# A change to a kernel

A Trainium2 kernel in Tile for eight cores. Each change is traced through the code before it is run; then its result is given, and at the end why.

## The inputs

From the reference program:

~~~python
D_MODEL = 2048
BATCH = 1
SEQ = 512
DEPTH = 1
MEM_LEN = 256
HEAD_DIM = 128
MOBA_HEADS = 8
MOBA_BLOCK = 256
MOBA_TOPK = 3
MOBA_Q_CHUNK = 16
DIL_CONFIGS = ((128, 1), (512, 4), (2048, 16))
DIL_HEADS_PER_GROUP = 4
MEM_HEADS = 4
MEM_HEAD_DIM = 256
ROPE_THETA = 10000.0
RMS_EPS = 1e-6
NEG = -1e30
N_BRANCH = 3
W_A = MOBA_HEADS * HEAD_DIM
W_B_QKV = len(DIL_CONFIGS) * DIL_HEADS_PER_GROUP * HEAD_DIM
W_B_OUT = DIL_HEADS_PER_GROUP * HEAD_DIM
W_M = MEM_HEADS * MEM_HEAD_DIM
IN_SPLITS = (W_A, W_A, W_A, W_A, W_B_QKV, W_B_QKV, W_B_QKV, W_B_OUT, W_M, W_M, N_BRANCH * D_MODEL)
IN_WIDTH = sum(IN_SPLITS)
kernel_name = "hybrid_moba_dilated_memory_gated"
_drawn_inputs = setup_float32
def setup_float32(seed: int = 0) -> dict:
    key = jax.random.key(0)
    ks = jax.random.split(key, 11)
    f32 = jnp.float32
    x = jax.random.normal(ks[0], (BATCH, SEQ, D_MODEL), f32)
    mem = jax.random.normal(ks[1], (BATCH, MEM_LEN, D_MODEL), f32)
    norm_in_g = 1.0 + 0.05 * jax.random.normal(ks[2], (DEPTH, D_MODEL), f32)
    norm_mem_g = 1.0 + 0.05 * jax.random.normal(ks[3], (D_MODEL,), f32)
    w_in = jax.random.normal(ks[4], (DEPTH, D_MODEL, IN_WIDTH), f32) * D_MODEL ** -0.5
    w_mem_kv = jax.random.normal(ks[5], (DEPTH, D_MODEL, 2 * W_M), f32) * D_MODEL ** -0.5
    w_proj_a = jax.random.normal(ks[6], (DEPTH, W_A, D_MODEL), f32) * W_A ** -0.5
    w_proj_b = jax.random.normal(ks[7], (DEPTH, W_B_OUT, D_MODEL), f32) * W_B_OUT ** -0.5
    w_proj_m = jax.random.normal(ks[8], (DEPTH, W_M, D_MODEL), f32) * W_M ** -0.5
    w_out = jax.random.normal(ks[9], (DEPTH, D_MODEL, D_MODEL), f32) * D_MODEL ** -0.5
    norm_final_g = 1.0 + 0.05 * jax.random.normal(ks[10], (D_MODEL,), f32)
    return {"x": x, "mem": mem, "norm_in_g": norm_in_g, "norm_mem_g": norm_mem_g,
            "w_in": w_in, "w_mem_kv": w_mem_kv, "w_proj_a": w_proj_a, "w_proj_b": w_proj_b,
            "w_proj_m": w_proj_m, "w_out": w_out, "norm_final_g": norm_final_g}
def setup_float32(seed=0):
    import zlib
    import numpy as np
    out = dict(_drawn_inputs(seed))
    spreads = {}
    factors = {'norm_in_g': 7.58, 'norm_mem_g': 8.0}
    for name, (base, spread) in spreads.items():
        noise = np.random.default_rng([zlib.crc32(name.encode()), seed]).standard_normal(out[name].shape)
        drawn = base * np.exp(spread * noise) if base else spread * noise
        out[name] = __import__('jax').numpy.asarray(drawn.astype(out[name].dtype))
    for name, factor in factors.items():
        out[name] = (out[name] * factor).astype(out[name].dtype)
    return out
def setup_inputs():
    return {k: jnp.asarray(v).astype(jnp.bfloat16) for k, v in setup_float32(0).items()}
~~~

## The kernel

This version passes the check below.

~~~python
import numpy as np
import ml_dtypes
from concourse import bass, mybir
BF, F16, F32 = mybir.dt.bfloat16, mybir.dt.float16, mybir.dt.float32
AF = mybir.ActivationFunctionType
OP = mybir.AluOpType
AX = mybir.AxisListType
ALL8 = ("core_a", "core_b", "hbm")
P = 128
NK = 16
D = 2048
EPS = 1e-6
NEG = -1e30
QA, KA, VA, ZA, QB, KB, VB, ZB, QM, ZM, GT = (
    0, 1024, 2048, 3072, 4096, 5632, 7168, 8704, 9216, 10240, 11264)
def input_shard_spec():
    return {
        "w_proj_a": (None, None, ALL8),
        "w_proj_b": (None, None, ALL8),
        "w_proj_m": (None, None, ALL8),
        "w_out": (None, None, ALL8),
        "w_mem_kv": (None, None, ALL8),
        "norm_final_g": (ALL8,),
    }
def _tables():
    pos = np.arange(512)
    seq = 2 * (pos % 256) + pos // 256
    half = 64
    inv = (np.float32(10000.0) ** (-np.arange(half, dtype=np.float32) / np.float32(half))).astype(np.float32)
    ang = (seq.astype(np.float32)[:, None] * inv[None, :]).astype(np.float32)
    cos = np.cos(ang).astype(np.float32).T
    sin = np.sin(ang).astype(np.float32).T
    rope = np.concatenate([np.concatenate([cos, cos], 0), np.concatenate([sin, sin], 0)], 1)
    perm = np.zeros((P, P), np.float32)
    for m in range(64):
        perm[m + 64, m] = -1.0
        perm[m, m + 64] = 1.0
    ident = np.eye(P, dtype=np.float32)
    s_q = seq.reshape(4, P)
    mask_a = np.zeros((P, 4, 512), np.float32)
    for qt in range(4):
        mask_a[:, qt, :] = np.where(seq[None, :] <= s_q[qt][:, None], 0.0, NEG)
    mask_b = np.zeros((2, P, 1536), np.float32)
    for par in range(2):
        own = 2 * np.arange(256) + par
        for t in range(2):
            sq = own[t * P:(t + 1) * P][:, None]
            allk = seq if t else np.concatenate([seq[0:128], seq[256:384]])
            ownk = own[: (t + 1) * P]
            parts = []
            for keys, win, dil in ((allk, 128, 1), (ownk, 512, 4), (ownk, 2048, 16)):
                dl = sq - keys[None, :]
                parts.append(np.where((dl >= 0) & (dl % dil == 0) & (dl <= win), 0.0, NEG))
            full = np.concatenate(parts, 1)
            if t == 0:
                mask_b[par, :, 0:512] = full
            else:
                mask_b[par, :, 512:1536] = full
    bf = ml_dtypes.bfloat16
    return (rope.astype(np.float16), perm.astype(np.float16), ident,
            mask_a.reshape(P, 2048).astype(bf), mask_b.reshape(2 * P, 1536).astype(bf))
def kernel(tc, ins, outs):
    nc = tc.nc
    out = outs[0][0]
    x, mem, w = ins["x"][0], ins["mem"][0], ins["w_in"][0]
    rope_np, perm_np, ident_np, mask_a_np, mask_b_np = _tables()
    rope_d = nc.inline_tensor(rope_np, name="rope_tab")
    perm_d = nc.inline_tensor(perm_np, name="perm_tab")
    ma_d = nc.inline_tensor(mask_a_np, name="mask_a_tab")
    mb_d = nc.inline_tensor(mask_b_np, name="mask_b_tab")
    pid = nc.sync.partition_id()
    vpid = nc.vector.partition_id()
    vpar, vpair = vpid % 2, vpid // 2
    par = pid % 2
    pair = pid // 2
    c128 = lambda base: bass.ds(base + pid * P, P)
    h128 = lambda base: bass.ds(base + pair * P, P)
    groups = [list(range(8))]
    RW = 272
    with (
        tc.sbuf_pool(name="one", bufs=1) as one,
        tc.sbuf_pool(name="wp", bufs=8) as wpool,
        tc.sbuf_pool(name="wk", bufs=2) as wk,
        tc.psum_pool(name="ps", bufs=1) as ps,
    ):
        def acc(n=512):
            return ps.tile([P, n], F32, name="acc", tag="acc", bufs=6)
        def tp(shape, dt):
            return ps.tile(shape, dt, name="tp", tag="tp", bufs=2)
        gmat = one.tile([32, P], BF, name="gmat")
        nc.scalar.dma_start(out=gmat[0:16, :], in_=ins["norm_in_g"][0].rearrange("(k p) -> k p", p=P))
        nc.scalar.dma_start(out=gmat[16:32, :], in_=ins["norm_mem_g"][:].rearrange("(k p) -> k p", p=P))
        xs = one.tile([P, 4, D], BF, name="xs", tag="xs")
        wg = one.tile([P, NK, 2, 256], BF, name="wg", tag="wg")
        xv = x.rearrange("(ih p two) d -> p two ih d", two=2, p=P)
        wv = w.rearrange("(k p) c -> p k c", p=P)
        def load_x(pr, k0, k1):
            nc.sync.dma_start(out=xs[:, 2 * pr:2 * pr + 2, k0 * P:k1 * P], in_=xv[:, pr, :, k0 * P:k1 * P])
        def load_wg(k0, k1):
            for i, br in ((0, 0), (1, 2)):
                nc.sync.dma_start(out=wg[:, k0:k1, i, :], in_=wv[:, k0:k1, bass.ds(GT + br * D + pid * 256, 256)])
        load_x(0, 0, 8)
        load_x(0, 8, 12)
        load_x(0, 12, 16)
        load_wg(0, 2)
        load_wg(2, 4)
        load_wg(4, 8)
        load_x(1, 0, 8)
        load_wg(8, 12)
        load_x(1, 8, 16)
        load_wg(12, 16)
        ms = one.tile([P, 2, D], BF, name="ms", tag="ms")
        nc.sync.dma_start(out=ms[:], in_=mem.rearrange("(t p) d -> p t d", p=P))
        def load_w(src, sl, wide=False):
            n = 256 if wide else P
            t = wpool.tile([P, NK, n], BF, name="w2" if wide else "w", tag="w2" if wide else "w", bufs=2 if wide else 9)
            nc.sync.dma_start(out=t[:], in_=src[:, :, sl])
            return t
        def load_at(dst, sl):
            nc.sync.dma_start(out=dst, in_=wv[:, :, sl])
            return dst
        kvv = ins["w_mem_kv"][0].rearrange("(k p) c -> p k c", p=P)
        ropeo = one.tile([P, 512], F16, name="ropeo")
        for i in range(2):
            nc.sync.dma_start(out=ropeo[:, i * 256:(i + 1) * 256],
                              in_=rope_d[:, bass.ds(i * 512 + par * 256, 256)])
        perm = one.tile([P, P], F16, name="perm")
        nc.sync.dma_start(out=perm[:], in_=perm_d[:, :])
        w_kb0 = load_w(wv, h128(KB))
        w_vb0 = load_w(wv, h128(VB))
        w_mkv = load_w(kvv, slice(0, 256), True)
        w_qm = load_w(wv, bass.ds(QM + pair * 256, 256), True)
        rope_t = one.tile([P, 1024], F16, name="rope", tag="u10")
        nc.sync.dma_start(out=rope_t[:], in_=rope_d[:, :])
        w_ka = load_w(wv, c128(KA))
        w_qa = load_w(wv, c128(QA))
        wx = one.tile([P, NK, 512], BF, name="wx", tag="xs")
        w_zm = load_at(wx[:, :, 0:256], bass.ds(ZM + pair * 256, 256))
        w_va = load_at(wx[:, :, 256:384], c128(VA))
        maska = one.tile([P, 4, 512], BF, name="maska", tag="u11")
        nc.sync.dma_start(out=maska[:], in_=ma_d[:, :].rearrange("p (q s) -> p q s", q=4))
        w_za = load_at(wx[:, :, 384:512], c128(ZA))
        w_kb1 = load_w(wv, h128(KB + 512))
        w_kb2 = load_w(wv, h128(KB + 1024))
        w_vb1 = load_w(wv, h128(VB + 512))
        w_vb2 = load_w(wv, h128(VB + 1024))
        w_qb = [load_w(wv, h128(QB + g * 512)) for g in range(3)]
        maskb = one.tile([P, 1536], BF, name="maskb")
        nc.sync.dma_start(out=maskb[:], in_=mb_d[bass.ds(par * P, P), :])
        w_zb = load_w(wv, h128(ZB))
        wlate = one.tile([P, 32, 256], BF, name="wlate", tag="wg")
        wpa, wpm, wo = wlate[:, 0:8], wlate[:, 8:16], wlate[:, 16:32]
        wpb = one.tile([P, 4, 256], BF, name="wpb")
        wgb = load_w(wv, bass.ds(GT + D + pid * 256, 256), True)
        for dst, nm in ((wpm, "w_proj_m"), (wpa, "w_proj_a"), (wpb[:], "w_proj_b"), (wo, "w_out")):
            nc.sync.dma_start(out=dst, in_=ins[nm][0].rearrange("(k p) c -> p k c", p=P))
        gf = one.tile([P, 256], BF, name="gf")
        nc.sync.dma_start(out=gf[:], in_=ins["norm_final_g"][:].unsqueeze(0).broadcast_to([P, 256]))
        xres = one.tile([P, 4, 256], BF, name="xres")
        for pr in range(2):
            nc.sync.dma_start(out=xres[:, 2 * pr:2 * pr + 2, :], in_=xv[:, pr, :, bass.ds(pid * 256, 256)])
        onh = one.tile([P, P], F16, name="onh")
        nc.gpsimd.memset(onh[:], 1.0)
        mhalf = one.tile([P, 4], F32, name="mhalf")
        nc.gpsimd.memset(mhalf[:], -0.5)
        idh = one.tile([P, P], F16, name="idh")
        nc.gpsimd.affine_select(out=idh[:], in_=onh[:], pattern=[[1, P]], compare_op=OP.is_equal, fill=0.0,
                                base=0, channel_multiplier=-1)
        gps = tp([P, 32], F32)
        nc.tensor.matmul(gps[:], lhsT=gmat[:], rhs=idh[0:32, 0:32], start=True, stop=True)
        gcol = one.tile([P, 32], F32, name="gcol")
        nc.scalar.copy(out=gcol[:], in_=gps[:])
        def rstd_of(ssum, n):
            v = wk.tile([P, n], F32, name="rsv", tag="rsv")
            nc.vector.tensor_scalar(out=v[:], in0=ssum, scalar1=1.0 / D, scalar2=EPS, op0=OP.mult, op1=OP.add)
            r = wk.tile([P, n], F32, name="rsr", tag="rsr")
            nc.gpsimd.tensor_tensor(out=r[:], in0=v[:], in1=mhalf[:, 0:n], op=OP.pow)
            return r
        hT = one.tile([P, NK, 512], F16, name="hT", tag="hT")
        hO = one.tile([P, NK, 256], F16, name="hO")
        ssx = one.tile([P, 4, 4], F32, name="ssx")
        mT = one.tile([P, NK, 256], F16, name="mT", tag="mT")
        xn16 = xs[:].bitcast(F16)
        mn = ms[:].bitcast(F16)
        gacc = [acc() for _ in range(4)]
        def square_sum(src, dst, act, n):
            junk = wk.tile([P, 1024], BF, name="junk", tag="pj")
            if act:
                nc.scalar.activation(out=junk[:, 0:n], in_=src, func=AF.Square, accum_out=dst)
            else:
                nc.vector.tensor_tensor_reduce(out=junk[:, 0:n], in0=src, in1=src, scale=1.0, scalar=0.0,
                                               op0=OP.mult, op1=OP.add, accum_out=dst)
        def row_stats(src, t0, ss):
            ch = ((0, 512), (512, 1024), (1024, 1536), (1536, 2048))
            for c, (lo, hi) in enumerate(ch):
                for t in range(2):
                    square_sum(src[:, t0 + t, lo:hi], ss[:, t, c:c + 1], t == 0, hi - lo)
            sr = wk.tile([P, 2], F32, name="sr", tag="sr")
            nc.vector.tensor_reduce(out=sr[:], in_=ss, axis=AX.X, op=OP.add)
            return rstd_of(sr[:], 2)
        def scale_rows(src, dst, t0, r, c):
            lo = c * 512
            for t in range(2):
                nc.vector.tensor_scalar(out=dst[:, t0 + t, lo:lo + 512], in0=src[:, t0 + t, lo:lo + 512],
                                        scalar1=r[:, t:t + 1], scalar2=None, op0=OP.mult)
        def to_T(src, t0, k, dst, g0, act=1):
            if (k // 2) % 2:
                t_ps = acc()[:].bitcast(F16)[:, 0:512].rearrange("p (a t q) -> p a t q", a=2, t=2)
            else:
                t_ps = tp([P, 2, 2, P], F16)[:]
            for kk in range(2):
                for t in range(2):
                    nc.tensor.transpose(t_ps[:, kk, t, :], src[:, t0 + t, (k + kk) * P:(k + kk + 1) * P], idh[:])
            for kk in range(2):
                i = t_ps[:, kk].rearrange("p t q -> p (t q)")
                if kk == act:
                    nc.scalar.mul(out=dst[:, k + kk, :], in_=i, mul=gcol[:, g0 + k + kk:g0 + k + kk + 1])
                else:
                    nc.vector.tensor_scalar(out=dst[:, k + kk, :], in0=i, scalar1=gcol[:, g0 + k + kk:g0 + k + kk + 1],
                                            scalar2=None, op0=OP.mult)
        def gates(h, k):
            for kk in (k, k + 1):
                for i in range(2):
                    for dt in range(2):
                        nc.tensor.matmul(gacc[i * 2 + dt][:, h * 256:(h + 1) * 256], lhsT=wg[:, kk, i, dt * P:(dt + 1) * P],
                                         rhs=hT[:, kk, h * 256:(h + 1) * 256], start=(kk == 0), stop=(kk == NK - 1))
        steps = [(h, k) for h in range(2) for k in range(0, NK, 2)]
        rx = {}
        def bring(i):
            h, k = steps[i]
            if k == 0:
                rx[h] = row_stats(xs, 2 * h, ssx[:, 2 * h:2 * h + 2, :])
            if k % 4 == 0:
                scale_rows(xs, xn16, 2 * h, rx[h], k // 4)
            to_T(xn16, 2 * h, k, hT[:, :, h * 256:(h + 1) * 256], 0)
        bring(0)
        bring(1)
        for i, (h, k) in enumerate(steps):
            if i + 2 < len(steps):
                bring(i + 2)
            gates(h, k)
        ssm = one.tile([P, 2, 4], F32, name="ssm")
        rm = row_stats(ms, 0, ssm[:])
        for c in range(4):
            scale_rows(ms, mn, 0, rm, c)
        for q in range(4):
            nc.vector.tensor_copy(out=hO[:, 4 * q:4 * q + 4, :], in_=hT[:, 4 * q:4 * q + 4, bass.ds(vpar * 256, 256)])
        tgt = one.tile([P, 3, 2, 512], F16, name="tgt")
        for j in range(4):
            nc.scalar.activation(out=tgt[:, 2 * (j // 2), j % 2, :], in_=gacc[j][:], func=AF.Tanh, scale=0.5)
        def proj(wt, rhs, n):
            a = acc()
            for k in range(NK):
                nc.tensor.matmul(a[:, 0:n], lhsT=wt[:, k, :], rhs=rhs[:, k, :], start=(k == 0), stop=(k == NK - 1))
            return a
        def proj_v(wts, lhs, ts):
            a = acc()
            n = len(wts) * P
            for i, t in enumerate(ts):
                for j, wt in enumerate(wts):
                    o = i * n + j * P
                    for k in range(NK):
                        nc.tensor.matmul(a[:, o:o + P], lhsT=lhs[:, k, t * P:(t + 1) * P], rhs=wt[:, k, :],
                                         start=(k == 0), stop=(k == NK - 1))
            return a
        def roped(a, n, cs, sn, dst):
            q16 = wk.tile([P, n], F16, name="q16", tag="q16")
            nc.scalar.copy(out=q16[:], in_=a[:, 0:n])
            rot = tp([P, n], F32)
            nc.tensor.matmul(rot[:], lhsT=perm[:], rhs=q16[:], start=True, stop=True)
            t1 = wk.tile([P, n], F16, name="t1", tag="t1")
            nc.vector.tensor_tensor(out=t1[:], in0=q16[:], in1=cs, op=OP.mult)
            t2 = wk.tile([P, n], F16, name="t2", tag="t2")
            nc.vector.tensor_tensor(out=t2[:], in0=rot[:], in1=sn, op=OP.mult)
            nc.vector.tensor_tensor(out=dst, in0=t1[:], in1=t2[:], op=OP.add)
        def silu2(a, n, dst):
            t = wk.tile([P, n], F16, name="zt", tag="zt")
            nc.scalar.activation(out=t[:], in_=a[:, 0:n], func=AF.Tanh, scale=0.5)
            nc.vector.scalar_tensor_tensor(out=dst, in0=t[:], scalar=1.0, in1=a[:, 0:n], op0=OP.add, op1=OP.mult)
        def softmax(sm, n, mx, sc):
            nb = wk.tile([P, 1], F32, name="nb", tag="nb", bufs=4)
            nc.vector.tensor_scalar(out=nb[:], in0=mx, scalar1=-sc, scalar2=None, op0=OP.mult)
            pr = wk.tile([P, n], F16, name="pr", tag="pj")
            l = wk.tile([P, 1], F32, name="l", tag="l", bufs=4)
            nc.scalar.activation(out=pr[:], in_=sm, func=AF.Exp, bias=nb[:], scale=sc, accum_out=l[:])
            rl = wk.tile([P, 1], F32, name="rl", tag="rl", bufs=4)
            nc.vector.reciprocal(out=rl[:], in_=l[:])
            nc.vector.tensor_scalar(out=pr[:], in0=pr[:], scalar1=rl[:], scalar2=None, op0=OP.mult)
            return pr
        def masked(sm, a, mask, mx):
            nc.vector.tensor_tensor_reduce(out=sm, in0=a, in1=mask, scale=1.0, scalar=-3e38,
                                           op0=OP.add, op1=OP.max, accum_out=mx)
        def transposed(pr, nblk, dst=None):
            if dst is None:
                pt = wk.tile([P, nblk, P], F16, name="pt", tag="pt")
                dst = pt[:]
            for g in range(0, nblk, 4):
                m = min(4, nblk - g)
                t_ps = tp([P, m, P], F16)
                for b in range(m):
                    nc.tensor.transpose(t_ps[:, b, :], pr[:, (g + b) * P:(g + b + 1) * P], idh[:])
                nc.vector.tensor_copy(out=dst[:, g:g + m, :], in_=t_ps[:])
            return dst
        sc = float(P) ** -0.5
        cosf, sinf = rope_t[:, 0:512], rope_t[:, 512:1024]
        coso, sino = ropeo[:, 0:256], ropeo[:, 256:512]
        mkva = one.tile([P, 8, 512], F16, name="mkva", tag="ms")
        kv0a = one.tile([P, 8, 512], F16, name="kv0a", tag="kv0a")
        with tc.collective(replica_groups=groups, shared_outs=[kv0a[:], mkva[:]], sems=2, stream="early") as cc:
            skv0 = one.tile([P, 512], F16, name="skv0")
            roped(proj(w_kb0, hO, 256), 256, coso, sino, skv0[:, 0:256])
            nc.scalar.copy(out=skv0[:, 256:512], in_=proj_v([w_vb0], hO, (0, 1))[:, 0:256])
            inc = cc.remote_dma_broadcast_einops(kv0a[:], skv0[:], remote_sem=cc.sems[0], repeat="R p c -> S p R c")
            cc.wait_inc(cc.sems[0], inc, acquire=[kv0a[:]])
            for k in range(0, NK, 2):
                to_T(mn, 0, k, mT, 16)
            smkv = one.tile([P, 512], F16, name="smkv")
            for et in range(2):
                nc.scalar.copy(out=smkv[:, et * 256:(et + 1) * 256], in_=proj(w_mkv[:, :, et * P:(et + 1) * P], mT, 256)[:, 0:256])
            inc = cc.remote_dma_broadcast_einops(mkva[:], smkv[:], remote_sem=cc.sems[1], repeat="R p c -> S p R c")
            cc.wait_inc(cc.sems[1], inc, acquire=[mkva[:]])
        qmT = one.tile([P, 2, 256], F16, name="qmT")
        for et in range(2):
            nc.scalar.copy(out=qmT[:, et, :], in_=proj(w_qm[:, :, et * P:(et + 1) * P], hO, 256)[:, 0:256])
        ka = one.tile([P, 512], F16, name="ka")
        roped(proj(w_ka, hT, 512), 512, cosf, sinf, ka[:])
        mk = one.tile([P, 2, 256], F16, name="mk")
        nc.vector.tensor_copy(out=mk[:].rearrange("p e m -> p (e m)"), in_=mkva[:, bass.ds(vpair, 1), :].rearrange("p o c -> p (o c)"))
        mvt = one.tile([P, 2, 256], F16, name="mvt")
        nc.vector.tensor_copy(out=mvt[:].rearrange("p e m -> p (e m)"), in_=mkva[:, bass.ds(vpair + 4, 1), :].rearrange("p o c -> p (o c)"))
        mv_ps = tp([P, 2, 2, P], F16)
        for mt in range(2):
            for et in range(2):
                nc.tensor.transpose(mv_ps[:, mt, et, :], mvt[:, et, mt * P:(mt + 1) * P], idh[:])
        mv = one.tile([P, 2, 256], F16, name="mv")
        nc.vector.tensor_copy(out=mv[:].rearrange("p t c -> p (t c)"), in_=mv_ps[:].rearrange("p t e c -> p (t e c)"))
        zmt = one.tile([P, 2, 256], F32, name="zmt", tag="u00")
        yM = one.tile([P, 8, 2, 256], BF, name="yM", tag="mT")
        yB = one.tile([P, 8, 256], BF, name="yB", tag="ms")
        kv0 = one.tile([P, 2, 512], F16, name="kv0")
        nc.vector.tensor_copy(out=kv0[:], in_=kv0a[:, bass.ds(vpair * 2, 2), :])
        yA = one.tile([P, 8, 512], BF, name="yA", tag="kv0a")
        mallt = one.tile([P, 4, 8, 256], BF, name="mallt", tag="xs")
        with tc.collective(replica_groups=groups, shared_outs=[yM[:], yB[:], yA[:], mallt[:]], sems=7, stream="mid") as cc:
            def gather(i, dst, src, pat):
                inc = cc.remote_dma_broadcast_einops(dst, src, remote_sem=cc.sems[i], repeat=pat)
                cc.wait_inc(cc.sems[i], inc, acquire=[dst])
            s_m = []
            for t in range(2):
                a = acc()
                for et in range(2):
                    nc.tensor.matmul(a[:, 0:256], lhsT=qmT[:, et, t * P:(t + 1) * P], rhs=mk[:, et, :],
                                     start=(et == 0), stop=(et == 1))
                s_m.append(a)
            qa = one.tile([P, 512], F16, name="qa")
            roped(proj(w_qa, hT, 512), 512, cosf, sinf, qa[:])
            for et in range(2):
                silu2(proj(w_zm[:, :, et * P:(et + 1) * P], hO, 256), 256, zmt[:, et, :])
            ptm = one.tile([P, 2, 2, P], F16, name="ptm")
            for t in range(2):
                mx = wk.tile([P, 1], F32, name="mx", tag="mx", bufs=4)
                nc.vector.tensor_reduce(out=mx[:], in_=s_m[t][:, 0:256], axis=AX.X, op=OP.max)
                pr = softmax(s_m[t][:, 0:256], 256, mx[:], 1.0 / 16.0)
                transposed(pr, 2, ptm[:, :, t, :])
            ym = one.tile([P, 2, 256], BF, name="ym")
            for et in range(2):
                a = acc()
                for mt in range(2):
                    nc.tensor.matmul(a[:, 0:256], lhsT=mv[:, mt, et * P:(et + 1) * P],
                                     rhs=ptm[:, mt, :, :].rearrange("p t q -> p (t q)"), start=(mt == 0), stop=(mt == 1))
                nc.vector.tensor_tensor(out=ym[:, et, :], in0=a[:, 0:256], in1=zmt[:, et, :], op=OP.mult)
            gather(0, yM[:], ym[:], "R p e q -> S p R e q")
            va = one.tile([P, 4, P], F16, name="va")
            nc.scalar.copy(out=va[:].rearrange("p t c -> p (t c)"), in_=proj_v([w_va], hT, range(4))[:])
            zat = one.tile([P, 512], F32, name="zat", tag="u01")
            yacc = acc()
            def a_scores(qt):
                full = qt % 2 == 1
                n = 512 if full else 256
                a = acc()
                if full:
                    rhs, mk_ = ka[:], maska[:, qt, :]
                else:
                    rhs = ka[:].rearrange("p (r i) -> p r i", r=2)[:, :, 0:P]
                    mk_ = maska[:, qt, :].rearrange("p (r i) -> p r i", r=2)[:, :, 0:P]
                av = a[:, 0:n] if full else a[:, 0:n].rearrange("p (r i) -> p r i", r=2)
                nc.tensor.matmul(av, lhsT=qa[:, qt * P:(qt + 1) * P], rhs=rhs, start=True, stop=True)
                sm = wk.tile([P, n], F32, name="sm", tag="sm")
                mx = wk.tile([P, 1], F32, name="mx", tag="mx", bufs=4)
                masked(sm[:] if full else sm[:].rearrange("p (r i) -> p r i", r=2), av, mk_, mx[:])
                return softmax(sm[:], n, mx[:], sc)
            def a_out(qt, pr):
                tiles = [0, 1, 2, 3] if qt % 2 else [0, 2]
                pt = transposed(pr, len(tiles))
                for b, vt in enumerate(tiles):
                    nc.tensor.matmul(yacc[:, qt * P:(qt + 1) * P], lhsT=va[:, vt, :], rhs=pt[:, b, :],
                                     start=(b == 0), stop=(b == len(tiles) - 1))
            prs = [a_scores(0), a_scores(1)]
            silu2(proj(w_za, hT, 512), 512, zat[:])
            a_out(0, prs[0])
            prs.append(a_scores(2))
            a_out(1, prs[1])
            prs.append(a_scores(3))
            kb1 = one.tile([P, 256], F16, name="kb1")
            roped(proj(w_kb1, hO, 256), 256, coso, sino, kb1[:])
            a_out(2, prs[2])
            kb2 = one.tile([P, 256], F16, name="kb2")
            roped(proj(w_kb2, hO, 256), 256, coso, sino, kb2[:])
            a_out(3, prs[3])
            ya = one.tile([P, 512], BF, name="ya")
            nc.vector.tensor_tensor(out=ya[:], in0=yacc[:], in1=zat[:], op=OP.mult)
            gather(1, yA[:], ya[:], "R p q -> S p R q")
            vg = one.tile([P, 2, 256], F16, name="vg")
            nc.scalar.copy(out=vg[:].rearrange("p t c -> p (t c)"), in_=proj_v([w_vb1, w_vb2], hO, (0, 1))[:])
            qb = [one.tile([P, 256], F16, name=f"qb{g}") for g in range(3)]
            for g in range(3):
                roped(proj(w_qb[g], hO, 256), 256, coso, sino, qb[g][:])
            kb0 = kv0[:, :, 0:256]
            vb0 = lambda r, ih: kv0[:, r, 256 + ih * P:256 + (ih + 1) * P]
            s0 = acc()
            nc.tensor.matmul(s0[:, 0:256].rearrange("p (r i) -> p r i", r=2), lhsT=qb[0][:, 0:P],
                             rhs=kb0[:, :, 0:P], start=True, stop=True)
            nc.tensor.matmul(s0[:, 256:384], lhsT=qb[1][:, 0:P], rhs=kb1[:, 0:P], start=True, stop=True)
            nc.tensor.matmul(s0[:, 384:512], lhsT=qb[2][:, 0:P], rhs=kb2[:, 0:P], start=True, stop=True)
            s1a, s1b = acc(), acc()
            nc.tensor.matmul(s1a[:].rearrange("p (r i) -> p r i", r=2), lhsT=qb[0][:, P:256], rhs=kb0, start=True, stop=True)
            nc.tensor.matmul(s1b[:, 0:256], lhsT=qb[1][:, P:256], rhs=kb1[:], start=True, stop=True)
            nc.tensor.matmul(s1b[:, 256:512], lhsT=qb[2][:, P:256], rhs=kb2[:], start=True, stop=True)
            sm0 = wk.tile([P, 512], F32, name="sm0", tag="sm")
            mx0 = wk.tile([P, 1], F32, name="mx", tag="mx", bufs=4)
            masked(sm0[:], s0[:], maskb[:, 0:512], mx0[:])
            pr0 = softmax(sm0[:], 512, mx0[:], sc)
            sm1 = wk.tile([P, 1024], F32, name="sm1", tag="sm")
            m2 = wk.tile([P, 2], F32, name="m2", tag="m2")
            masked(sm1[:, 0:512], s1a[:], maskb[:, 512:1024], m2[:, 0:1])
            masked(sm1[:, 512:1024], s1b[:], maskb[:, 1024:1536], m2[:, 1:2])
            mx1 = wk.tile([P, 1], F32, name="mx", tag="mx", bufs=4)
            nc.vector.tensor_tensor(out=mx1[:], in0=m2[:, 0:1], in1=m2[:, 1:2], op=OP.max)
            pr1 = softmax(sm1[:], 1024, mx1[:], sc)
            zbt = one.tile([P, 256], F32, name="zbt")
            silu2(proj(w_zb, hO, 256), 256, zbt[:])
            yb_ps = acc()
            def b_out(t, pr):
                if t == 0:
                    vts = [vb0(0, 0), vb0(1, 0), vg[:, 0, 0:P], vg[:, 0, P:]]
                else:
                    vts = [vb0(r, ih) for r in range(2) for ih in range(2)]
                    vts += [vg[:, 0, 0:P], vg[:, 1, 0:P], vg[:, 0, P:], vg[:, 1, P:]]
                pt = transposed(pr, len(vts))
                for b, vt in enumerate(vts):
                    nc.tensor.matmul(yb_ps[:, t * P:(t + 1) * P], lhsT=vt, rhs=pt[:, b, :],
                                     start=(b == 0), stop=(b == len(vts) - 1))
            def proj_am(hf, dt):
                a = acc()
                dsl = slice(dt * P, (dt + 1) * P)
                for j in range(8):
                    nc.tensor.matmul(a[:, 256:512], lhsT=wpm[:, j, dsl], rhs=yM[:, (j // 2) * 2 + hf, j % 2, :],
                                     start=(j == 0), stop=(j == 7))
                for j in range(8):
                    nc.tensor.matmul(a[:, 0:256], lhsT=wpa[:, j, dsl], rhs=yA[:, j, hf * 256:(hf + 1) * 256],
                                     start=(j == 0), stop=(j == 7))
                u = one.tile([P, 2, 256], F32, name=f"u{hf}{dt}", tag=f"u{hf}{dt}")
                for br, o in ((0, 0), (2, 1)):
                    nc.vector.scalar_tensor_tensor(out=u[:, o, :], in0=tgt[:, br, dt, hf * 256:(hf + 1) * 256], scalar=1.0,
                                                   in1=a[:, o * 256:(o + 1) * 256], op0=OP.add, op1=OP.mult)
                nc.gpsimd.tensor_tensor(out=u[:, 0, :], in0=u[:, 0, :], in1=u[:, 1, :], op=OP.add)
                return u
            def gate_b(dt):
                a = proj(wgb[:, :, dt * P:(dt + 1) * P], hT, 512)
                nc.scalar.activation(out=tgt[:, 1, dt, :], in_=a[:], func=AF.Tanh, scale=0.5)
            gate_b(0)
            b_out(0, pr0)
            b_out(1, pr1)
            yb = one.tile([P, 256], BF, name="yb")
            nc.vector.tensor_tensor(out=yb[:], in0=yb_ps[:, 0:256], in1=zbt[:], op=OP.mult)
            gather(2, yB[:], yb[:], "R p q -> S p R q")
            gate_b(1)
            for hf in range(2):
                us = [proj_am(hf, dt) for dt in range(2)]
                a = acc()
                mg = wk.tile([P, 2, 2, P], BF, name="mg", tag="mg")
                for dt in range(2):
                    for j in range(4):
                        nc.tensor.matmul(a[:, dt * 256:(dt + 1) * 256], lhsT=wpb[:, j, dt * P:(dt + 1) * P],
                                         rhs=yB[:, 2 * j + hf, :], start=(j == 0), stop=(j == 3))
                    tb = wk.tile([P, 256], F32, name="tb", tag="q16")
                    nc.vector.scalar_tensor_tensor(out=tb[:], in0=tgt[:, 1, dt, hf * 256:(hf + 1) * 256], scalar=1.0,
                                                   in1=a[:, dt * 256:(dt + 1) * 256], op0=OP.add, op1=OP.mult)
                    nc.vector.tensor_tensor(out=mg[:, :, dt, :], in0=us[dt][:, 0, :].rearrange("p (t q) -> p t q", t=2),
                                            in1=tb[:].rearrange("p (t q) -> p t q", t=2), op=OP.add)
                for ih in range(2):
                    t = 2 * hf + ih
                    gather(3 + t, mallt[:, t], mg[:, ih].rearrange("p d q -> p (d q)"), "R p q -> S p R q")
        ov = out.rearrange("(ih p two) d -> two ih p d", two=2, p=P)
        rcvt = one.tile([P, 4, 8, RW // 2], F32, name="rcvt", tag="hT")
        with tc.collective(replica_groups=groups, shared_outs=[rcvt[:]], sems=4, stream="late") as cc:
            for t in range(4):
                a = acc()
                for j in range(8):
                    for dt in range(2):
                        nc.tensor.matmul(a[:, 0:256], lhsT=mallt[:, t, j, dt * P:(dt + 1) * P], rhs=wo[:, 2 * j + dt, :],
                                         start=(dt == 0 and j == 0), stop=(dt == 1 and j == 7))
                xn = wk.tile([P, 256], F32, name="xn", tag="t1")
                nc.vector.scalar_tensor_tensor(out=xn[:], in0=a[:, 0:256], scalar=0.25, in1=xres[:, t, :], op0=OP.mult, op1=OP.add)
                snd = one.tile([P, RW // 2], F32, name=f"snd{t}")
                nc.gpsimd.memset(snd[:, 129:RW // 2], 0.0)
                junk2 = wk.tile([P, 256], BF, name="junk2", tag="zt")
                nc.scalar.activation(out=junk2[:], in_=xn[:], func=AF.Square, accum_out=snd[:, 128:129])
                nc.vector.tensor_tensor(out=snd[:, 0:128].bitcast(BF), in0=xn[:], in1=gf[:], op=OP.mult)
                rcv = rcvt[:, t]
                inc = cc.remote_dma_broadcast_einops(rcv, snd[:], remote_sem=cc.sems[t], repeat="R p c -> S p R c")
                cc.wait_inc(cc.sems[t], inc, acquire=[rcv])
                ssf = wk.tile([P, 1], F32, name="ssf", tag="ssf")
                nc.vector.tensor_reduce(out=ssf[:], in_=rcv[:, :, 128:129].rearrange("p r o -> p (r o)"), axis=AX.X, op=OP.add)
                vf = wk.tile([P, 1], F32, name="vf", tag="vf")
                nc.vector.tensor_scalar(out=vf[:], in0=ssf[:], scalar1=1.0 / D, scalar2=EPS, op0=OP.mult, op1=OP.add)
                sf = wk.tile([P, 1], F32, name="sf", tag="sf")
                nc.scalar.activation(out=sf[:], in_=vf[:], func=AF.Sqrt)
                rf = wk.tile([P, 1], F32, name="rf", tag="rf")
                nc.vector.reciprocal(out=rf[:], in_=sf[:])
                ot = wpool.tile([P, 8, 256], BF, name="ot", tag="w", bufs=9)
                nc.vector.tensor_scalar(out=ot[:], in0=rcv[:, :, 0:128].bitcast(BF), scalar1=rf[:], scalar2=None, op0=OP.mult)
                nc.sync.dma_start(out=ov[t // 2, t % 2], in_=ot[:].rearrange("p r c -> p (r c)"))
~~~

## The check

Each version is built for the chip and then run in the instruction-level simulator with its race detector on. The run must end, and the outputs must be finite and agree with the reference within bounds. A version can fail by a data race, a semaphore race, a deadlock, NaN or inf, wrong values, a read of memory that it has not written, or a refusal by the build. The simulator fills memory that was never written with NaN and refuses most reads of bytes that still belong to an earlier tile. Tile gives a tile its slot at its first write; tiles of one tag take their slots in the order in which the code first writes them, while other ready work may be reordered; a deadlock over slots is found when the kernel is built.

## Change 1, to the kernel above

~~~diff
--- before.py
+++ after.py
@@ -113,7 +113,7 @@
         nc.sync.dma_start(out=ms[:], in_=mem.rearrange("(t p) d -> p t d", p=P))
         def load_w(src, sl, wide=False):
             n = 256 if wide else P
-            t = wpool.tile([P, NK, n], BF, name="w2" if wide else "w", tag="w2" if wide else "w", bufs=2 if wide else 9)
+            t = wpool.tile([P, NK, n], BF, name="w2" if wide else "w", tag="w2" if wide else "w", bufs=2 if wide else 7)
             nc.sync.dma_start(out=t[:], in_=src[:, :, sl])
             return t
         def load_at(dst, sl):
@@ -129,25 +129,25 @@
         w_kb0 = load_w(wv, h128(KB))
         w_vb0 = load_w(wv, h128(VB))
         w_mkv = load_w(kvv, slice(0, 256), True)
-        w_qm = load_w(wv, bass.ds(QM + pair * 256, 256), True)
+        wx = one.tile([P, NK, 512], BF, name="wx", tag="xs")
+        w_ka = load_at(wx[:, :, 0:128], c128(KA))
         rope_t = one.tile([P, 1024], F16, name="rope", tag="u10")
         nc.sync.dma_start(out=rope_t[:], in_=rope_d[:, :])
-        w_ka = load_w(wv, c128(KA))
-        w_qa = load_w(wv, c128(QA))
-        wx = one.tile([P, NK, 512], BF, name="wx", tag="xs")
-        w_zm = load_at(wx[:, :, 0:256], bass.ds(ZM + pair * 256, 256))
-        w_va = load_at(wx[:, :, 256:384], c128(VA))
+        w_qa = load_at(wx[:, :, 128:256], c128(QA))
         maska = one.tile([P, 4, 512], BF, name="maska", tag="u11")
         nc.sync.dma_start(out=maska[:], in_=ma_d[:, :].rearrange("p (q s) -> p q s", q=4))
+        w_va = load_at(wx[:, :, 256:384], c128(VA))
         w_za = load_at(wx[:, :, 384:512], c128(ZA))
         w_kb1 = load_w(wv, h128(KB + 512))
         w_kb2 = load_w(wv, h128(KB + 1024))
         w_vb1 = load_w(wv, h128(VB + 512))
         w_vb2 = load_w(wv, h128(VB + 1024))
         w_qb = [load_w(wv, h128(QB + g * 512)) for g in range(3)]
+        w_qm = load_w(wv, bass.ds(QM + pair * 256, 256), True)
+        w_zb = load_w(wv, h128(ZB))
+        w_zm = load_w(wv, bass.ds(ZM + pair * 256, 256), True)
         maskb = one.tile([P, 1536], BF, name="maskb")
         nc.sync.dma_start(out=maskb[:], in_=mb_d[bass.ds(par * P, P), :])
-        w_zb = load_w(wv, h128(ZB))
         wlate = one.tile([P, 32, 256], BF, name="wlate", tag="wg")
         wpa, wpm, wo = wlate[:, 0:8], wlate[:, 8:16], wlate[:, 16:32]
         wpb = one.tile([P, 4, 256], BF, name="wpb")
@@ -304,7 +304,7 @@
         sc = float(P) ** -0.5
         cosf, sinf = rope_t[:, 0:512], rope_t[:, 512:1024]
         coso, sino = ropeo[:, 0:256], ropeo[:, 256:512]
-        mkva = one.tile([P, 8, 512], F16, name="mkva", tag="ms")
+        mkva = one.tile([P, 8, 512], F16, name="mkva")
         kv0a = one.tile([P, 8, 512], F16, name="kv0a", tag="kv0a")
         with tc.collective(replica_groups=groups, shared_outs=[kv0a[:], mkva[:]], sems=2, stream="early") as cc:
             skv0 = one.tile([P, 512], F16, name="skv0")
@@ -319,57 +319,20 @@
                 nc.scalar.copy(out=smkv[:, et * 256:(et + 1) * 256], in_=proj(w_mkv[:, :, et * P:(et + 1) * P], mT, 256)[:, 0:256])
             inc = cc.remote_dma_broadcast_einops(mkva[:], smkv[:], remote_sem=cc.sems[1], repeat="R p c -> S p R c")
             cc.wait_inc(cc.sems[1], inc, acquire=[mkva[:]])
-        qmT = one.tile([P, 2, 256], F16, name="qmT")
-        for et in range(2):
-            nc.scalar.copy(out=qmT[:, et, :], in_=proj(w_qm[:, :, et * P:(et + 1) * P], hO, 256)[:, 0:256])
-        ka = one.tile([P, 512], F16, name="ka")
-        roped(proj(w_ka, hT, 512), 512, cosf, sinf, ka[:])
-        mk = one.tile([P, 2, 256], F16, name="mk")
-        nc.vector.tensor_copy(out=mk[:].rearrange("p e m -> p (e m)"), in_=mkva[:, bass.ds(vpair, 1), :].rearrange("p o c -> p (o c)"))
-        mvt = one.tile([P, 2, 256], F16, name="mvt")
-        nc.vector.tensor_copy(out=mvt[:].rearrange("p e m -> p (e m)"), in_=mkva[:, bass.ds(vpair + 4, 1), :].rearrange("p o c -> p (o c)"))
-        mv_ps = tp([P, 2, 2, P], F16)
-        for mt in range(2):
-            for et in range(2):
-                nc.tensor.transpose(mv_ps[:, mt, et, :], mvt[:, et, mt * P:(mt + 1) * P], idh[:])
-        mv = one.tile([P, 2, 256], F16, name="mv")
-        nc.vector.tensor_copy(out=mv[:].rearrange("p t c -> p (t c)"), in_=mv_ps[:].rearrange("p t e c -> p (t e c)"))
         zmt = one.tile([P, 2, 256], F32, name="zmt", tag="u00")
         yM = one.tile([P, 8, 2, 256], BF, name="yM", tag="mT")
-        yB = one.tile([P, 8, 256], BF, name="yB", tag="ms")
+        yB = one.tile([P, 8, 256], BF, name="yB")
         kv0 = one.tile([P, 2, 512], F16, name="kv0")
-        nc.vector.tensor_copy(out=kv0[:], in_=kv0a[:, bass.ds(vpair * 2, 2), :])
-        yA = one.tile([P, 8, 512], BF, name="yA", tag="kv0a")
+        yA = one.tile([P, 8, 512], BF, name="yA", tag="ms")
         mallt = one.tile([P, 4, 8, 256], BF, name="mallt", tag="xs")
         with tc.collective(replica_groups=groups, shared_outs=[yM[:], yB[:], yA[:], mallt[:]], sems=7, stream="mid") as cc:
             def gather(i, dst, src, pat):
                 inc = cc.remote_dma_broadcast_einops(dst, src, remote_sem=cc.sems[i], repeat=pat)
                 cc.wait_inc(cc.sems[i], inc, acquire=[dst])
-            s_m = []
-            for t in range(2):
-                a = acc()
-                for et in range(2):
-                    nc.tensor.matmul(a[:, 0:256], lhsT=qmT[:, et, t * P:(t + 1) * P], rhs=mk[:, et, :],
-                                     start=(et == 0), stop=(et == 1))
-                s_m.append(a)
+            ka = one.tile([P, 512], F16, name="ka")
+            roped(proj(w_ka, hT, 512), 512, cosf, sinf, ka[:])
             qa = one.tile([P, 512], F16, name="qa")
             roped(proj(w_qa, hT, 512), 512, cosf, sinf, qa[:])
-            for et in range(2):
-                silu2(proj(w_zm[:, :, et * P:(et + 1) * P], hO, 256), 256, zmt[:, et, :])
-            ptm = one.tile([P, 2, 2, P], F16, name="ptm")
-            for t in range(2):
-                mx = wk.tile([P, 1], F32, name="mx", tag="mx", bufs=4)
-                nc.vector.tensor_reduce(out=mx[:], in_=s_m[t][:, 0:256], axis=AX.X, op=OP.max)
-                pr = softmax(s_m[t][:, 0:256], 256, mx[:], 1.0 / 16.0)
-                transposed(pr, 2, ptm[:, :, t, :])
-            ym = one.tile([P, 2, 256], BF, name="ym")
-            for et in range(2):
-                a = acc()
-                for mt in range(2):
-                    nc.tensor.matmul(a[:, 0:256], lhsT=mv[:, mt, et * P:(et + 1) * P],
-                                     rhs=ptm[:, mt, :, :].rearrange("p t q -> p (t q)"), start=(mt == 0), stop=(mt == 1))
-                nc.vector.tensor_tensor(out=ym[:, et, :], in0=a[:, 0:256], in1=zmt[:, et, :], op=OP.mult)
-            gather(0, yM[:], ym[:], "R p e q -> S p R e q")
             va = one.tile([P, 4, P], F16, name="va")
             nc.scalar.copy(out=va[:].rearrange("p t c -> p (t c)"), in_=proj_v([w_va], hT, range(4))[:])
             zat = one.tile([P, 512], F32, name="zat", tag="u01")
@@ -415,6 +378,27 @@
             qb = [one.tile([P, 256], F16, name=f"qb{g}") for g in range(3)]
             for g in range(3):
                 roped(proj(w_qb[g], hO, 256), 256, coso, sino, qb[g][:])
+            qmT = one.tile([P, 2, 256], F16, name="qmT")
+            for et in range(2):
+                nc.scalar.copy(out=qmT[:, et, :], in_=proj(w_qm[:, :, et * P:(et + 1) * P], hO, 256)[:, 0:256])
+            mk = one.tile([P, 2, 256], F16, name="mk")
+            nc.vector.tensor_copy(out=mk[:].rearrange("p e m -> p (e m)"), in_=mkva[:, bass.ds(vpair, 1), :].rearrange("p o c -> p (o c)"))
+            mvt = one.tile([P, 2, 256], F16, name="mvt")
+            nc.vector.tensor_copy(out=mvt[:].rearrange("p e m -> p (e m)"), in_=mkva[:, bass.ds(vpair + 4, 1), :].rearrange("p o c -> p (o c)"))
+            mv_ps = tp([P, 2, 2, P], F16)
+            for mt in range(2):
+                for et in range(2):
+                    nc.tensor.transpose(mv_ps[:, mt, et, :], mvt[:, et, mt * P:(mt + 1) * P], idh[:])
+            mv = one.tile([P, 2, 256], F16, name="mv")
+            nc.vector.tensor_copy(out=mv[:].rearrange("p t c -> p (t c)"), in_=mv_ps[:].rearrange("p t e c -> p (t e c)"))
+            s_m = []
+            for t in range(2):
+                a = acc()
+                for et in range(2):
+                    nc.tensor.matmul(a[:, 0:256], lhsT=qmT[:, et, t * P:(t + 1) * P], rhs=mk[:, et, :],
+                                     start=(et == 0), stop=(et == 1))
+                s_m.append(a)
+            nc.vector.tensor_copy(out=kv0[:], in_=kv0a[:, bass.ds(vpair * 2, 2), :])
             kb0 = kv0[:, :, 0:256]
             vb0 = lambda r, ih: kv0[:, r, 256 + ih * P:256 + (ih + 1) * P]
             s0 = acc()
@@ -430,13 +414,29 @@
             mx0 = wk.tile([P, 1], F32, name="mx", tag="mx", bufs=4)
             masked(sm0[:], s0[:], maskb[:, 0:512], mx0[:])
             pr0 = softmax(sm0[:], 512, mx0[:], sc)
-            sm1 = wk.tile([P, 1024], F32, name="sm1", tag="sm")
+            sm1 = wpool.tile([P, 1024], F32, name="sm1", tag="w", bufs=7)
             m2 = wk.tile([P, 2], F32, name="m2", tag="m2")
             masked(sm1[:, 0:512], s1a[:], maskb[:, 512:1024], m2[:, 0:1])
             masked(sm1[:, 512:1024], s1b[:], maskb[:, 1024:1536], m2[:, 1:2])
             mx1 = wk.tile([P, 1], F32, name="mx", tag="mx", bufs=4)
             nc.vector.tensor_tensor(out=mx1[:], in0=m2[:, 0:1], in1=m2[:, 1:2], op=OP.max)
             pr1 = softmax(sm1[:], 1024, mx1[:], sc)
+            for et in range(2):
+                silu2(proj(w_zm[:, :, et * P:(et + 1) * P], hO, 256), 256, zmt[:, et, :])
+            ptm = one.tile([P, 2, 2, P], F16, name="ptm")
+            for t in range(2):
+                mx = wk.tile([P, 1], F32, name="mx", tag="mx", bufs=4)
+                nc.vector.tensor_reduce(out=mx[:], in_=s_m[t][:, 0:256], axis=AX.X, op=OP.max)
+                pr = softmax(s_m[t][:, 0:256], 256, mx[:], 1.0 / 16.0)
+                transposed(pr, 2, ptm[:, :, t, :])
+            ym = one.tile([P, 2, 256], BF, name="ym")
+            for et in range(2):
+                a = acc()
+                for mt in range(2):
+                    nc.tensor.matmul(a[:, 0:256], lhsT=mv[:, mt, et * P:(et + 1) * P],
+                                     rhs=ptm[:, mt, :, :].rearrange("p t q -> p (t q)"), start=(mt == 0), stop=(mt == 1))
+                nc.vector.tensor_tensor(out=ym[:, et, :], in0=a[:, 0:256], in1=zmt[:, et, :], op=OP.mult)
+            gather(0, yM[:], ym[:], "R p e q -> S p R e q")
             zbt = one.tile([P, 256], F32, name="zbt")
             silu2(proj(w_zb, hO, 256), 256, zbt[:])
             yb_ps = acc()
@@ -518,6 +518,6 @@
                 nc.scalar.activation(out=sf[:], in_=vf[:], func=AF.Sqrt)
                 rf = wk.tile([P, 1], F32, name="rf", tag="rf")
                 nc.vector.reciprocal(out=rf[:], in_=sf[:])
-                ot = wpool.tile([P, 8, 256], BF, name="ot", tag="w", bufs=9)
+                ot = wpool.tile([P, 8, 256], BF, name="ot", tag="w", bufs=7)
                 nc.vector.tensor_scalar(out=ot[:], in0=rcv[:, :, 0:128].bitcast(BF), scalar1=rf[:], scalar2=None, op0=OP.mult)
                 nc.sync.dma_start(out=ov[t // 2, t % 2], in_=ot[:].rearrange("p r c -> p (r c)"))
~~~

### Trace

1. The diff, hunk by hunk.
 - `load_w`: tag `w` goes from 9 to 7 slots of 16·128·2 = 4096 B.
 - Loads: `w_ka` and `w_qa` leave tag `w` for columns 0:128 and 128:256 of `wx` (tag `xs`). `w_qm` and `w_zm` become `w2` tiles loaded late, and `w_zb` precedes `maskb`.
 - `mkva` and `yB` get their own tags, and `yA` moves from tag `kv0a` to `ms`.
 - The memory branch (`qmT`, `mk`, `mvt`, `mv`, `s_m`) and the `kv0` copy move to after the `qb` projections; `ka` moves into the mid collective.
 - `sm1` moves from tag `sm` to tag `w`.
 - The rest of the memory branch (`zmt`, `ptm`, `ym`, `gather(0, ...)`) moves between `pr1` and `zbt`.
 - `ot` takes `bufs=7`.

2. Space. Tag `w` loses 2·4096 = 8192 B. `mkva` adds 8·512·2 = 8192 B and `yB` adds 8·256·2 = 4096 B. Tag `sm` falls from 2·4096 to 2·2048 B because its largest tile is now [P, 512] F32, giving back 4096 B. `sm1` is 1024·4 = 4096 B, exactly one `w` slot. `ms` and `kv0a` stay at 8192 B each. The net change is 0 bytes, so the footprint equals that of a version that built.

3. Tag `w`: can seven slots stall the loads? First writes are kb0, vb0, kb1, kb2, vb1, vb2, qb0, which fill the seven. Then qb1 takes kb0's slot and qb2 takes vb0's; both are read in the early collective. zb takes kb1's, freed by `roped(proj(w_kb1, hO, 256), ...)` in mid. That projection and the work before it need `wx`, `maska` and `rope_t`, all loaded earlier in the code. `sm1` takes a slot freed by kb2, vb1 or a later weight, each already projected. No load feeds its own release here.

4. Tag `w2`: w_mkv and w_qm take the two slots; w_zm follows w_mkv, whose last reader fills `smkv` in early. wgb follows w_qm, last read by `qmT`. The loads listed after wgb are `wpm`, `wpa`, `wpb`, `wo`, `gf` and `xres`, none of which `qmT` reads. The chain is open-ended and so closes without a cycle.

5. `wx` columns: 0:128, 128:256, 256:384 and 384:512 are disjoint, each written by its `load_at` before its `proj` or `proj_v`. `mallt` shares tag `xs` and must wait for `wx`. The last `wx` reader is `silu2(proj(w_za, hT, 512), ...)`, ahead of the first gather into `mallt`, and no `wx` reader needs the data of a gather. The order stands.

6. Remote tiles. `yA` in `ms` follows `ms`, whose last reads are `to_T(mn, 0, k, mT, 16)` in early. `kv0a` and `mkva` are now sole owners, so late reads find them intact. Their waits, `cc.wait_inc(cc.sems[0], inc, acquire=[kv0a[:]])` and the twin for `mkva`, remain before the moved reads. Gathers 0, 1 and 2 keep separate semaphores, so issuing 1 before 0 cannot let one increment satisfy the other's wait.

7. PSUM tag `acc`, six banks. At the worst point `s_m[0]`, `s_m[1]`, `s0`, `s1a` and `s1b` are live: five banks. The first `w_zm` projection takes the sixth and `silu2` frees it. Would rotation force the second `w_zm` projection onto `s_m[0]`'s bank? The gate loop holds four `gacc` tiles while `to_T` takes six or more further `acc` tiles, so slots are taken from whatever is free. `s0`, `s1a` and `s1b` also free up once `masked` has read them. Banks suffice.

8. Tag `pj`. `softmax` holds `pr = wk.tile([P, n], F16, name="pr", tag="pj")`, and the pool is `tc.sbuf_pool(name="wk", bufs=2)`, with no override on that tile: two slots. The MoBA trips are: `prs[0]`, `prs[1]` fill both; `a_out(0, prs[0])` precedes `a_scores(2)`; `a_out(1, prs[1])` precedes `a_scores(3)`; `a_out(2)` and `a_out(3)` free both. Never more than two are live.

9. Next in the new order come `pr0 = softmax(sm0[:], ...)` and `pr1 = softmax(sm1[:], 1024, ...)`, filling both slots. Their only readers outside `softmax` are `b_out(0, pr0)` and `b_out(1, pr1)`, through `transposed(pr, len(vts))`. Both calls stand after `gate_b(0)`, far below the moved memory block. The memory block now calls `pr = softmax(s_m[t][:, 0:256], 256, mx[:], 1.0 / 16.0)` before them: a third `pj` tile while two are held. In the earlier version this softmax stood ahead of the MoBA scores, and each `pr` was consumed by `transposed(pr, 2, ptm[:, :, t, :])` before more were needed.

10. Can reordering of ready work rescue it by running `b_out(0, pr0)` first? The third `pr` is first written by the Exp activation, which waits for `pr0` or `pr1` to be released. Releasing `pr0` needs the transposes in `b_out(0)`, which write `t_ps = tp([P, m, P], F16)`. Tag `tp` is first written in code order, and the memory block's `transposed(pr, 2, ...)` creates a `tp` tile for t = 0 and one for t = 1 ahead of `b_out`'s. Those tiles are first written by transposes reading the third and fourth `pr`. So the `tp` tile of `b_out(0)` waits on memory `tp`, that on memory `pr`, that on the release of `pr0`, and that on `b_out(0)`. The cycle is closed.

11. Is there another way out? `pr1` is no help: its transposes come even later in `tp` order. Tag `acc` adds a second lock, since the `ym` accumulators and the `zbt` projection precede `yb_ps` in first-write order and `ym` needs `ptm`. No timing changes this, because the tag order and the slot count are fixed in the code.

12. Remaining places. `kv0` is copied from `kv0a` before `kb0` is used; `mk`, `mvt` and `mv` precede their matmuls; `zmt` is written before `ym` reads it. `mx` has four slots, and each is consumed by its own softmax. VectorE reads one PSUM operand in `silu2` and in the `ym` product, with the other input in SBUF, as the Trainium skill's PSUM page requires of a VectorE instruction. Nothing here is met earlier.

13. Weighing. Space, weights, `acc` banks and semaphores all close. The one fault is the two-slot `pj` tag: `pr0` and `pr1` are held across a third softmax whose transposes come ahead of theirs in the `tp` tag. It holds on every schedule, and a cycle over slots is reported while the kernel is built. The forecast is a deadlock.

Verdict before the run: it deadlocks (chance of passing: 4 in 100).

### Result

The version deadlocked.

~~~text
concourse.bass_interp.DeadlockException: Deadlock detected!
Tile pr_1288 (needed by I-1290, InstActivation from kernel.py::285) is waiting for a slot of tag 'pj' of pool 'wk' (bufs=2); all of that tag's slots are held by pr_1223, pr_1237.
If the tiles on a line above must be live at the same time, raise bufs= for their tag or give some of them another tag.
Core 0, ins I-1292, InstReciprocal from kernel.py::287 deadlocked waiting for instruction I-1290, InstActivation from kernel.py::285 to complete in instruction I-1292
Core 0, ins I-1293, InstTensorScalarPtr from kernel.py::288 deadlocked waiting for instruction I-1292, InstReciprocal from kernel.py::287 to complete in instruction I-1293
Core 0, ins I-1293, InstTensorScalarPtr from kernel.py::288 deadlocked waiting for instruction I-1290, InstActivation from kernel.py::285 to complete in instruction I-1293
Core 0, ins I-1295, InstMatmult from kernel.py::301 deadlocked waiting for instruction I-1293, InstTensorScalarPtr from kernel.py::288 to complete in instruction I-1295
Core 0, ins I-1296, InstMatmult from kernel.py::301 deadlocked waiting for instruction I-1293, InstTensorScalarPtr from kernel.py::288 to complete in instruction I-1296
Core 0, ins I-1296, InstMatmult from kernel.py::301 deadlocked waiting for instruction I-1295, InstMatmult from kernel.py::301 to start in instruction I-1296
Core 0, ins I-1297, InstTensorCopy from kernel.py::302 deadlocked waiting for instruction I-1295, InstMatmult from kernel.py::301 to complete in instruction I-1297
Core 0, ins I-1297, InstTensorCopy from kernel.py::302 deadlocked waiting for instruction I-1296, InstMatmult from kernel.py::301 to complete in instruction I-1297
Core 0, ins I-1304, InstActivation from kernel.py::285 deadlocked waiting for instruction I-1290, InstActivation from kernel.py::285 to start in instruction I-1304
Core 0, ins I-1306, InstReciprocal from kernel.py::
~~~

## Trying a fix

Steps 9 and 10 found this fault: pr_1288 is the memory branch's `pr`, its Exp is I-1290, and pr_1223 and pr_1237 are `pr0` and `pr1`, holding both `pj` slots. The memory tiles need a tag that is free there; `zt` is, at no added space.

~~~diff
--- before.py
+++ after.py
@@ -278,8 +278,8 @@
             nc.scalar.activation(out=t[:], in_=a[:, 0:n], func=AF.Tanh, scale=0.5)
             nc.vector.scalar_tensor_tensor(out=dst, in0=t[:], scalar=1.0, in1=a[:, 0:n], op0=OP.add, op1=OP.mult)
-        def softmax(sm, n, mx, sc):
+        def softmax(sm, n, mx, sc, tag="pj"):
             nb = wk.tile([P, 1], F32, name="nb", tag="nb", bufs=4)
             nc.vector.tensor_scalar(out=nb[:], in0=mx, scalar1=-sc, scalar2=None, op0=OP.mult)
-            pr = wk.tile([P, n], F16, name="pr", tag="pj")
+            pr = wk.tile([P, n], F16, name="pr", tag=tag)
             l = wk.tile([P, 1], F32, name="l", tag="l", bufs=4)
             nc.scalar.activation(out=pr[:], in_=sm, func=AF.Exp, bias=nb[:], scale=sc, accum_out=l[:])
@@ -428,5 +428,5 @@
                 mx = wk.tile([P, 1], F32, name="mx", tag="mx", bufs=4)
                 nc.vector.tensor_reduce(out=mx[:], in_=s_m[t][:, 0:256], axis=AX.X, op=OP.max)
-                pr = softmax(s_m[t][:, 0:256], 256, mx[:], 1.0 / 16.0)
+                pr = softmax(s_m[t][:, 0:256], 256, mx[:], 1.0 / 16.0, "zt")
                 transposed(pr, 2, ptm[:, :, t, :])
             ym = one.tile([P, 2, 256], BF, name="ym")
~~~

`pj` then carries only `pr0` and `pr1` there. Both `w_zm` calls of `silu2` release their `zt` tiles before the memory softmaxes, whose transposes release theirs before the `w_zb` call needs one. Each `pr` takes 512 B of a 1024 B slot, so the footprint stays. The risk left is a fault hidden by the first, in `acc` or the reordered gathers; the counts of live `acc` banks stay at six or fewer, so passing is likely. Chance of passing: 88 in 100.

The patched version passed the check.

The pass confirms that the message named the blocking fault and that the rest of change 1 holds together in the check; the patched version was not run on a chip. The patch cures the fault and keeps the new order. It gives up some freedom: the memory `pr` tiles and the `silu2` temporaries now share two `zt` slots. `pr1` could instead take tag `w`, as `sm1` does; that was not run.

## Why change 1 failed

The code decides it: tag `pj` of pool `wk` has two slots, and a third tile may be first written only after an earlier one is released. `pr0` and `pr1` are released by transposes that come behind the memory branch's in tag `tp`, and tiles of one tag are first written in code order.

In the kernel before the change the same softmax lines stood ahead of the MoBA scores. Each memory `pr` was read by `transposed(pr, 2, ptm[:, :, t, :])`, with no `pr0` or `pr1` held.

On a chip. The build stops while the instructions are being ordered, so no program exists and nothing reaches a chip.

The trace in hindsight. Steps 8 to 10 decided it, and they hold.

Step 1 says "`w_qm` and `w_zm` become `w2` tiles"; `w_qm` was already loaded with `True`, so only `w_zm` joins `w2`.

Step 11 says "Tag `acc` adds a second lock". It does not: outside `softmax`, `pr0` is read only by the transposes in `transposed`, which write `tp`; `yb_ps` is written by later matmuls that read `pt`. The `tp` order alone closes the cycle.

The byte sum of step 2 recounts to net 0, and the patch adds nothing, since its tiles fit the `zt` slots. The patched version keeps the seven `w` slots and the same `acc` allocations, and it passed, which bears out steps 3 and 7 for the check.

To carry over. When a block that takes tiles of a shared tag is moved, count the tiles of that tag still awaiting a later reader at the new place, against its `bufs`. Where the block then needs a slot that only that reader can free, check that the reader can run without the block: it cannot if it needs a result of the block, or if a tile that it writes comes, in its tag, behind a tile of the block that waits for the missing slot.
